# A change to a kernel

A Trainium2 kernel in raw Bass. Each change is traced through the code before it is run; then its result is given, and at the end why.

## The inputs

From the reference program:

~~~python
D_MODEL = 1024
BATCH = 1
SEQ = 512
DEPTH = 2
DEC_BATCH = 1
DEC_SEQ = 64
PAST_LEN = 512
CHUNK = 64
N_A_LAYERS = DEPTH // 2
N_B_LAYERS = DEPTH - N_A_LAYERS
M_HEADS = 8
M_DV = D_MODEL // M_HEADS
M_DK = M_DV // 2
M_IN = 2 * M_HEADS * M_DK + 2 * D_MODEL + 2 * M_HEADS
A_HEADS = 8
A_DH = D_MODEL // (2 * A_HEADS)
N_BUCKETS = 32
MAX_DISTANCE = 128
Q_BLOCK = 128
D_FF = -(-8 * D_MODEL // (3 * 256)) * 256
EPS = 1e-6
NEG_BIG = -1e30
kernel_name = 'yoco_mlstm_diffattn_stream_step'
_drawn_inputs = setup_inputs
def setup_inputs(seed: int = 0) -> dict:
    key = jax.random.key(seed)
    ks = jax.random.split(key, 40)
    def nrm(k, shape, scale):
        return jax.random.normal(k, shape, jnp.float32) * scale
    def gain(k, shape):
        return 1.0 + nrm(k, shape, 0.02)
    fan = D_MODEL ** -0.5
    b_in = nrm(ks[12], (N_A_LAYERS, M_HEADS), 0.1)
    b_f = jnp.linspace(3.0, 6.0, M_HEADS, dtype=jnp.float32)[None, :] + nrm(ks[13], (N_A_LAYERS, M_HEADS), 0.1)
    return {
        'x_prompt': nrm(ks[0], (BATCH, SEQ, D_MODEL), 1.0),
        'x_sample': nrm(ks[1], (DEC_BATCH, DEC_SEQ, D_MODEL), 1.0),
        'c_prompt': nrm(ks[2], (BATCH, D_MODEL), 1.0),
        'c_sample': nrm(ks[3], (DEC_BATCH, D_MODEL), 1.0),
        'state_mlstm_C': nrm(ks[4], (N_A_LAYERS, DEC_BATCH, M_HEADS, M_DK, M_DV), 0.1),
        'state_mlstm_n': nrm(ks[5], (N_A_LAYERS, DEC_BATCH, M_HEADS, M_DK), 0.1),
        'state_mlstm_m': jax.random.uniform(ks[6], (N_A_LAYERS, DEC_BATCH, M_HEADS), jnp.float32, 0.0, 2.0),
        'cache_k': nrm(ks[7], (DEC_BATCH, PAST_LEN, A_HEADS, 2, A_DH), 1.0),
        'cache_v': nrm(ks[8], (DEC_BATCH, PAST_LEN, A_HEADS, 2 * A_DH), 1.0),
        'ada_w': nrm(ks[9], (DEPTH, D_MODEL, 6 * D_MODEL), 0.5 * fan),
        'ada_b': nrm(ks[10], (DEPTH, 6 * D_MODEL), 0.02),
        'norm_g': gain(ks[11], (DEPTH, 2, D_MODEL)),
        'mlstm_w_in': nrm(ks[14], (N_A_LAYERS, D_MODEL, M_IN), fan),
        'mlstm_b_gates': jnp.concatenate([b_in, b_f], axis=-1),
        'mlstm_head_g': gain(ks[15], (N_A_LAYERS, M_HEADS, M_DV)),
        'mlstm_w_out': nrm(ks[16], (N_A_LAYERS, D_MODEL, D_MODEL), fan),
        'kv_norm_g': gain(ks[17], (D_MODEL,)),
        'w_k': nrm(ks[18], (D_MODEL, D_MODEL), fan),
        'w_v': nrm(ks[19], (D_MODEL, D_MODEL), fan),
        'k_norm_g': gain(ks[20], (A_DH,)),
        'attn_w_q': nrm(ks[21], (N_B_LAYERS, D_MODEL, D_MODEL), fan),
        'q_norm_g': gain(ks[22], (N_B_LAYERS, A_DH)),
        'attn_lambda': nrm(ks[23], (N_B_LAYERS, 4, A_DH), 0.1),
        'attn_head_g': gain(ks[24], (N_B_LAYERS, 2 * A_DH)),
        'attn_w_o': nrm(ks[25], (N_B_LAYERS, D_MODEL, D_MODEL), fan),
        'rel_bias': nrm(ks[26], (N_BUCKETS, A_HEADS), 0.5),
        'ffn_w_gate': nrm(ks[27], (DEPTH, D_MODEL, D_FF), fan),
        'ffn_w_up': nrm(ks[28], (DEPTH, D_MODEL, D_FF), fan),
        'ffn_w_down': nrm(ks[29], (DEPTH, D_FF, D_MODEL), D_FF ** -0.5),
    }
def setup_inputs(seed=0):
    import zlib
    import numpy as np
    out = dict(_drawn_inputs(seed))
    spreads = {}
    factors = {'mlstm_head_g': 8.0,
     'kv_norm_g': 2.85,
     'k_norm_g': 2.943,
     'q_norm_g': 8.0,
     'attn_head_g': 99.202,
     'cache_v': 35.438}
    for name, (base, spread) in spreads.items():
        noise = np.random.default_rng([zlib.crc32(name.encode()), seed]).standard_normal(out[name].shape)
        drawn = base * np.exp(spread * noise) if base else spread * noise
        out[name] = __import__('jax').numpy.asarray(drawn.astype(out[name].dtype))
    for name, factor in factors.items():
        out[name] = (out[name] * factor).astype(out[name].dtype)
    return out
~~~

## The kernel

This version passes the check below. Parts that the changes do not touch are left out, as marked.

~~~python
import math
from contextlib import ExitStack
import numpy as np
import concourse.bass as bass
from concourse import mybir
F32 = mybir.dt.float32
F32R = mybir.dt.float32r
ALU = mybir.AluOpType
ACT = mybir.ActivationFunctionType
AX = mybir.AxisListType
P = 128
D = 1024
KT = D // P
TP, TS = 512, 64
T = TP + TS
HT = T // 2
PH = TP - HT
TW = T + 2
TT = 5
H = 8
DK = 64
# ... lines 22 to 64 left out
        self.eng, self.sem, self.n, self.turns = eng, sem, 0, 0
# ... lines 66 to 68 left out
    def wait(self, but=0):
        self.eng.wait_ge(self.sem, self.turns + (self.n - but))
def loop(eng, count, body, steps=None, per_turn=0):
# ... lines 72 to 81 left out
        steps.n, steps.turns = start + per_turn * count, 0
def build(nc, x_in, cond, consts, small, oh_line, table, w_stream, w_down, ada_w, c0n_in, kcache, vcache,
          line_dram, y_out, cp_out, cs_out, m_out, k_out, vp_out, vs_out):
    with ExitStack() as ctx:
        sem = lambda name: ctx.enter_context(nc.semaphore(name))
        psum = ctx.enter_context(nc.psum_tensor("psum", [P, 8, 512], F32))
        base = -(-nc.sbuf_base // 32) * 32
        top = [base]
        def at(name, shape, offset, dt=F32):
# ... lines 91 to 132 left out
        qk = at("qk", [P, 8, T], off)
        kw = at("kw", [P, TT, H, DK], off + 8 * T * 4)
        vm = at("vm", [P, TT, H, 130], off + (8 * T + TT * H * DK) * 4)
        assert (8 * T + TT * H * (DK + 130)) * 4 <= 2 * FH * T * 4
        long_rows = at("long_rows", [H, 4, T], buf_at[1])
        qw = at("qw", [P, 4, TW], buf_at[1] + 4 * TW * 4)
        dec = at("dec", [P, H, TW], buf_at[1] + half_act)
# ... lines 140 to 161 left out
        bias_s = at("bias_s", [P, 2, T], qn_off + 12 * T)
        bias_p = [at(f"bias_p{s}", [P, 512], off) for s, off in enumerate((ring_at, o1))]
        kc_sb = [at(f"kc_sb{s}", [P, PAST], off + 2048) for s, off in enumerate((ring_at, o1))]
        vc_sb = [at(f"vc_sb{s}", [P, 4, P], off + 4096) for s, off in enumerate((ring_at, o1))]
        sc = at("sc", [P, 3, 1024], o1 + 6144)
        atr = at("atr", [P, 2, 512], o1 + 18432)
        selr = at("selr", [P, 2, DK], o1 + 22528)
        q_sb = at("q_sb", [P, 2, T], o1 + 23040)
        zq, yq, tq = (at(f"q_norm{n}", [P, T], o1 + 23040 + (8 + 4 * n) * T) for n in range(3))
        spare = o1 + 2 * half_act - TW * 4
        spare_at = spare // 32 * 32
        skip = (spare - spare_at) // 4
        assert spare_at >= o1 + 23040 + 20 * T
        o_late = [at(f"o_late{h}", [P, T], key_at[h]) for h in range(4, H)]
        o_place = [at("o_early", [P, T], key_at[0])] * 2 + [at("o_third", [P, T], key_at[2]), o_late[0]] + o_late
        early_hi = [at("early_hi0", [P, skip + T], spare_at, F32R)[:, skip:skip + T]]
        early_hi += [at(f"early_hi{h}", [P, T], values_at + (h - 1) * T * 4, F32R) for h in range(1, 4)]
        early_lo = [at(f"early_lo{h}", [P, T], key_at[n], F32R) for h, n in enumerate((1, 3, 0, 2))]
        ident = cst[:, C_ID:C_ID + P]
        one_col = cst[:, C_ONE:C_ONE + 1]
        cs_in = tmp[:, 5, 0:2 * KT].rearrange("p (k g) -> p k g", g=2)
        cs_tiles = [cst[:, C_HEAD:C_HEAD + P].rearrange("p (k c) -> p k c", c=32),
                    cst[:, C_MEAN + 32:C_MEAN + P].rearrange("p (k c) -> p k c", c=32),
                    cs_last[:, :].unsqueeze(1)]
        cs_col = lambda k: cs_tiles[0][:, k, :] if k < 4 else cs_tiles[1][:, k - 4, :] if k < 7 else cs_last[:, :]
        mean_sq = cst[:, C_MEAN:C_MEAN + 1].broadcast_to([P, P])
        LAMC, VEC = tiny[:, 0:1], tiny[:, 1:2]
        halves = lambda bank, lo=0, n=HT: psum[:, bank:bank + 2, lo:lo + n]
        as2 = lambda ap: ap.rearrange("p (a b) -> p a b", a=2)
        def head_part(part, h, c0=0, c1=T):
            return (early_hi, early_lo)[part][h][:, c0:c1] if h < 4 else act[BUF[A_O]][part][:, h, c0:c1]
        cond_ready, params_ready, line_in = sem("cond_ready"), sem("params_ready"), sem("line_in")
        x_in_sem = [sem(f"x_in{c}") for c in range(4)]
        mod_first = sem("mod_first")
        line_stored, line_done, line_mm = sem("line_stored"), sem("line_done"), sem("line_mm")
        line_back, line_spread = sem("line_back"), sem("line_spread")
        ada_first_in = [sem(f"ada_first_in{g}") for g in range(ADA_START // 2)]
# ... lines 199 to 204 stand in the diff
        unit_done = sem("unit_done")
        evac = [sem(f"evac{s}") for s in range(2)]
        v_tail, v_tail_lo, samples_ready = sem("v_tail"), sem("v_tail_lo"), sem("samples_ready")
        sq_ready, acc_done, ms_ready, ms_read, y0_ready, rstd_ready = (
            sem(n) for n in ("sq_ready", "acc_done", "ms_ready", "ms_read", "y0_ready", "rstd_ready"))
        hi_ready = [sem(f"hi_ready{a}") for a in range(7)]
        lo_ready = [sem(f"lo_ready{a}") for a in range(7)]
        waited = sem("waited")
        dve_step, act_step, pool_step = sem("dve_step"), sem("act_step"), sem("pool_step")
        sg_ready, hf_ready, hhi_ready, hid_ready = (
            sem(n) for n in ("sg_ready", "hf_ready", "hhi_ready", "hid_ready"))
        absf_ready, log_ready, rows_ready, floor_ready, c0n_loaded, m_stored = (
            sem(n) for n in ("absf_ready", "log_ready", "rows_ready", "floor_ready", "c0n_loaded", "m_stored"))
        c_zero = sem("c_zero")
        rows_stored, dec_masked, dec_ready, qw_ready = (
            sem(n) for n in ("rows_stored", "dec_masked", "dec_ready", "qw_ready"))
        rows_in = [sem(f"rows_in{g}") for g in range(2)]
        vones, acol_mm, wnew_ready, ktr_ready, kw_ready = (
            sem(n) for n in ("vones", "acol_mm", "wnew_ready", "ktr_ready", "kw_ready"))
        s_ready, p_ready, state_mm, state_out, state_stored = (
            sem(n) for n in ("s_ready", "p_ready", "state_mm", "state_out", "state_stored"))
        den_read, ssq_ready, z_ready, fy_ready, f_ready, hn_act, hn_dve, turned, vn_ready = (
            sem(n) for n in ("den_read", "ssq_ready", "z_ready", "fy_ready", "f_ready", "hn_act", "hn_dve", "turned", "vn_ready"))
        ksq_ready, kms_ready, ky_ready, kz_ready, k_ready = (
            sem(n) for n in ("ksq_ready", "kms_ready", "ky_ready", "kz_ready", "k_ready"))
        rcol_ready, kv_stored, mask_ready = sem("rcol_ready"), sem("kv_stored"), sem("mask_ready")
        lam_dot, lam_exp, xr_ready = sem("lam_dot"), sem("lam_exp"), sem("xr_ready")
        q_half_mm, q_half_read = sem("q_half_mm"), sem("q_half_read")
        diag_ready, wexp_ready, pv_done = sem("diag_ready"), sem("wexp_ready"), sem("pv_done")
        stream_in = [sem(f"stream_in{s}") for s in range(2)]
        sc_mm, scored, exped, weighted, at_mm, at_ready, av_done = (
            sem(n) for n in ("sc_mm", "scored", "exped", "weighted", "at_mm", "at_ready", "av_done"))
        o_out, osq_ready, oms_ready, oz_ready, oy_ready, ov_ready = (
            sem(n) for n in ("o_out", "osq_ready", "oms_ready", "oz_ready", "oy_ready", "ov_ready"))
        o_half_mm, o_half_read, o_done, o_x = sem("o_half_mm"), sem("o_half_read"), sem("o_done"), sem("o_x")
        y_stored = sem("y_stored")
        first_gate = sem("first_gate")
# ... lines 242 to 245 left out
            if name in SUM_NO:
                return w_sum4[:, :, :] if name == "S4" else w_sum[:, SUM_NO[name] - 1]
            tiles = raw[:, (d + int(name[1]) - 1) % 2, :].rearrange("p (k c) -> p k c", c=P)
            return tiles[:, int(name[2]) - 1:2 * MK:2, :]
        def product_used(eng, hf, g):
            n, j = divmod(g, 7)
            if j < 6:
                eng.wait_ge(ring_used, 24 * hf + 6 * n + j + 1)
            else:
                eng.wait_ge(unit_done, U_FFN1 + hf * FFN_HALF + 2 * FH + 2 * n + 2)
        def ring_free(eng, hf, g):
            if g >= 4:
                product_used(eng, hf, g - 4)
            else:
                eng.wait_ge(unit_done, U_FFN1 + hf * FFN_HALF + 2 * FH - (g < 2))
        R_IG, R_F, R_T, R_B, R_A, R_MU, R_NEG, R_W = range(8)
        R_FLOOR = R_T
        short_rows = tmp[0:H, 0:4, :]
        row = lambda r, c0=0, c1=T: (short_rows if r < R_A else long_rows)[:, r % 4, c0:c1]
        acol = tiny[:, 8:48].rearrange("p (t h) -> p t h", h=H)
        wnew = tiny[:, 48:88].rearrange("p (t h) -> p t h", h=H)
        ssq, den5, z5, y5, t5, f5 = (tiny[:, c:c + TT] for c in (88, 93, 98, 103, 108, 113))
        floor = tmp[:, 3, 128:168].rearrange("p (t h) -> p t h", h=H)
        keep = tmp[:, 3, 168:184].rearrange("p (a j) -> p a j", j=4)
        ends = tmp[0:H, 4, 0:40].rearrange("p (t h) -> p t h", h=H)
        wend = tmp[0:H, 4, 40:44]
        tmp_at = c0n_at - 6 * T * 4
        samples = [at(f"samples{n}", [P, KT, P], off, F32R) for n, off in enumerate((tmp_at + (4 * T + 64) * 4, c0n_at))]
        cp_sb = [at("cp_sb", [P, 2, 129], tail_at[3]), tmp[:, 3, 184:442].rearrange("p (q e) -> p q e", q=2)]
        pbuf, sg = tmp[:, 0:2, :], tmp[:, 4:6, :]
        hn = [tmp[:, 2, j * P:(j + 1) * P] for j in range(4)] + [tmp[0:TS, 3, 0:P]]
        hv = rstd
        rcol = tiny[:, 120:125]
        zcol, ycol, tcol = tiny[:, 125:130], tiny[:, 130:135], tiny[:, 135:140]
        mx, nmx, den, rec = (tiny[:, c:c + 6].rearrange("p (g c) -> p g c", c=2) for c in (140, 146, 152, 158))
        lam4 = tiny[:, 164:168]
        EPSC = tiny[:, 170:171]
# ... lines 283 to 289 stand in the diff
        by_unit = lambda ap: ap.rearrange("p (u c) -> p u c", c=32)
        block = ctx.enter_context(nc.Block())
        def wait_evac(eng, u0, i=0):
            if u0 // 2 > 0:
                eng.wait_ge(evac[u0 % 2], i + u0 // 2)
        def separate(eng):
            eng.sem_inc(waited, 1)
        @block.sync
        def _(sp):
            def load_unit(u0, i=0):
                src, blocks = (w_down, FH) if is_down(u0) else (w_stream, KT)
                if u0 >= 2:
                    sp.wait_ge(lo_split, i * 2 + (u0 - 1))
                sp.dma_start(raw[:, u0 % 2, 0:blocks * P], src[i * 2 + stream_index(u0)]).then_inc(raw_in[u0 % 2], 16)
            def load_ada(n0, i=0):
                p = (n0 - ADA_START) // 2
                if p >= 1:
                    sp.wait_ge(ada_mv, i + p)
                sp.dma_start(ada_ring[:, n0 % 2].rearrange("p k c -> p (k c)"), ada_w[i * 2 + n0]).then_inc(ada_in[n0 % 2], 16)
            def load_quad(q, parts):
                if q == 0:
                    sp.wait_ge(unit_done, U_OUT + 8)
                else:
                    sp.wait_ge(quad_mv, q)
                for j in parts:
                    sp.dma_start(ada_quad[:, j].rearrange("p k c -> p (k c)"), ada_w[ADA_QUADS + 4 * q + j]).then_inc(quad_in, 16)
            def load_pairs(u0, pairs, ada0=None):
                def pair(i):
                    for j in range(2):
                        load_unit(u0 + j, i)
                        if ada0 is not None:
                            load_ada(ada0 + j, i)
                loop(sp, pairs, pair)
            sp.dma_start(cs_in, cond).then_inc(cond_ready, 16)
            sp.dma_start(oh_sb[:, :], oh_line).then_inc(line_in, 16)
            sp.dma_start(tab_sb[:, :], table).then_inc(line_in, 16)
            for c in range(4):
# ... lines 327 to 343 left out
            for a in range(2):
                if a == 0:
                    sp.wait_ge(c_zero, 1)
                sp.dma_start(c0n[a * DK:(a + 1) * DK, :, a, :], c0n_in[:, a::2, :]).then_inc(c0n_loaded, 16)
# ... lines 348 to 350 left out
            def load_rows(h):
                if h == 0:
                    sp.wait_ge(rows_stored, 32)
                    sp.wait_ge(line_stored, 16)
                    sp.dma_start(m_out, row(R_MU, TP - 1)).then_inc(m_stored, 16)
                a, p = h % 2, h // 2
                sp.dma_start(dec[:, h, 0:T], line_dram[h, 1:2, 0:T].broadcast_to([P, T])).then_inc(rows_in[h // 4], 16)
                sp.dma_start(qw[a * DK:(a + 1) * DK, p, P:T], line_dram[h, 2:3, P:T].broadcast_to([DK, T - P])).then_inc(rows_in[h // 4], 16)
# ... lines 359 to 543 left out
        def _(pe):
            mm = pe.matmul
            def project(u0, i, parts, nk=KT, shift=0, ready=None, bank=None, k0=0, k1=None, weights=None, free=None):
# ... lines 547 to 555 left out
                for k in range(k0, nk if k1 is None else k1):
                    if ready:
                        pe.wait_ge(ready[0], ready[1] + k)
                    for n, (wp, ap) in enumerate(SPLIT3):
                        for half in range(2):
                            n_cols = HT + 2 * (half and shift)
                            last = mm(psum[:, b + half, 0:n_cols], weights[wp][:, k, :],
# ... lines 563 to 566 left out
            def matvec(rows, w, done):
                for k in range(KT):
                    for j in range(4):
                        r = slice(32 * j, 32 * j + 32)
                        last = mm(by_unit(rows[r]), cs_col(k), w(k)[:, :, r], start=(k == 0), stop=(k == KT - 1))
                last.then_inc(done, 1)
            def modulate(p):
                for half in range(2):
                    pe.wait_ge(ada_in[half], 16 * (p + 1))
                matvec(pair_rows(p), lambda k: ada_ring[:, :, k, :], ada_mv)
# ... lines 577 to 580 left out
            def project_values(u0, a, tails, ada0=None, between=None, free=None, banks=(range(TT), range(TT))):
                parts, pairs = act[BUF[a]], samples[tails // 2]
                for nh in range(2):
                    for kp in range(4):
# ... lines 585 to 587 left out
                        for kk in range(2):
                            k = 2 * kp + kk
                            for tt in range(TT):
# ... lines 591 to 602 left out
                                for n, (wp, ap) in enumerate(products):
                                    w = w_parts[s][wp][:, 4 * kk:4 * kk + 4].rearrange("p k c -> p (k c)")
                                    tokens = pairs[:, k, :] if ap == 2 else parts[ap][:, k, t0:t0 + P]
                                    last = mm(psum[:, banks[nh][tt], :], tokens, w,
                                              start=(k == 0 and n == 0), stop=(k == KT - 1 and n == len(products) - 1))
                        last.then_inc(unit_done, 1)
                        if ada0 is not None and kp % 2 == 1:
                            modulate(ada0 + 2 * nh + kp // 2)
                        if between is not None:
                            between(4 * nh + kp)
            def norm_sums(n):
                pe.wait_ge(acc_done, 8 * n + 8)
                for half in range(2):
                    last = mm(psum[:, 6 + half, 0:HT], mean_sq,
# ... lines 617 to 619 left out
            for half in range(2):
                n = LINE // 2
                mm(psum[0:H, 2 + half, 0:n], tab_sb[:, :], oh_sb[:, half * n:(half + 1) * n],
# ... lines 623 to 644 left out
            pe.wait_ge(mod_first, KT)
            project(U_Q + 1, 0, act[0], weights=w_q1)
            modulate(0)
            for p in range(1, 4):
                project(U_Q + 2 * p, 0, act[0])
                project(U_Q + 2 * p + 1, 0, act[0])
                modulate(p)
            def columns():
                pe.wait_ge(floor_ready, 1)
                for r, c in ((R_A, 0), (R_FLOOR, 40)):
                    for tt in range(TT):
                        n = P if tt < 4 else TS
                        pe.transpose(psum[0:n, 6, c + 8 * tt:c + 8 * tt + 8], row(r, tt * P, tt * P + n), ident[0:H, 0:H])
                pe.wait_ge(diag_ready, 1)
                mm(psum[:, 6, 80:120], one_col[0:H].broadcast_to([H, P]), ends, start=True, stop=True)
                for h in range(H):
                    o, c = DK * (h % 2), 120 + 4 * (h // 2)
                    last = mm(psum[o:o + DK, 6, c:c + 4], ident[0:H, h:h + 1].broadcast_to([H, DK]), wend, start=True, stop=True)
                last.then_inc(acol_mm, 1)
            def turn_keys(tt):
                if tt >= TT:
                    return
                n = P if tt < 4 else TS
                if tt == 0:
                    pe.wait_ge(wexp_ready, 1)
                    pe.wait_ge(evac[0], 5)
                    pe.wait_ge(evac[1], 4)
                else:
                    pe.wait_ge(kw_ready, tt)
                for f in range(4):
                    last = pe.transpose(psum[0:n, 6, f * P:(f + 1) * P], qk[:, 4 + f, tt * P:tt * P + n], ident)
                last.then_inc(ktr_ready, 1)
            columns()
            project_values(U_V, A_IN, 0, ada0=4, between=turn_keys)
            pe.wait_ge(v_tail, 2)
            pe.wait_ge(vones, 1)
            pe.wait_ge(kw_ready, TT)
# ... lines 682 to 694 stand in the diff
                    pe.wait_ge(state_out, p)
                for j in range(TT):
                    n = P if j < 4 else TS
                    b, c = (3, TS + 129 * j) if j < 3 else (4, P + 129 * (j - 3))
                    for a in range(2):
                        last = mm(psum[a * DK:(a + 1) * DK, b, c:c + 129], kw[0:n, j, 2 * p + a, :], vm[0:n, j, 2 * p + a, 0:129],
                                  start=True, stop=True)
                last.then_inc(state_mm, 1)
            def core_values(h):
                a, p = h % 2, h // 2
                pe.wait_ge(p_ready, h + 1)
                pe.wait_ge(state_out, p + 1)
                pe.wait_ge(qw_ready, p + 1)
# ... lines 708 to 713 stand in the diff
                        mm(out_tile(j), qw[:, p, j * P:j * P + n], c_sb[j - 1][:, a, :] if j < 4 else c0n[:, p, a, :], start=True, stop=False)
                    last = mm(out_tile(j), pbuf[:, h % 2, j * P:j * P + n], vm[:, j, h, 0:129], start=(j == 0), stop=True)
                last.then_inc(pv_done, 1)
            def core_turn(h):
                pe.wait_ge(hn_act, h + 1)
                pe.wait_ge(hn_dve, h + 1)
                for j in range(4):
                    pe.transpose(psum[:, 6, j * P:(j + 1) * P], hn[j], ident)
                pe.transpose(psum[:, 7, 0:TS], hn[4], ident[0:TS, 0:TS]).then_inc(turned, 1)
# ... lines 723 to 729 stand in the diff
                if h >= 1:
                    core_turn(h - 1)
                project(U_O + h, 0, act[0], bank=0, k0=6)
                if h % 2 == 0:
# ... lines 734 to 741 stand in the diff
            project(U_OUT, 0, act[1], ready=(lo_ready[A_HN], 1), k0=5, k1=KT - 1)
            project(U_OUT + 1, 0, act[1], k1=2)
            project(U_OUT, 0, act[1], ready=(lo_ready[A_HN], 1), k0=KT - 1)
            project(U_OUT + 1, 0, act[1], k0=2)
            pe.wait_ge(mod_ready, 2)
            modulate(12)
            for p in range(1, 4):
                project(U_OUT + 2 * p, 0, act[1])
                project(U_OUT + 2 * p + 1, 0, act[1])
                modulate(12 + p)
            def mixed(j, ap, k):
                even, odd = 2 * k, 2 * k + 1
                return (hid[ap][:, even, 0:HT],
                        hid[ap][:, odd, 0:HT],
                        hid[0][:, even, HT:T] if ap else mix_hi[:, 2, k],
                        hid[1][:, even, HT:T] if ap else mix_hi[:, 3, k],
                        (mix_lo if ap else mix_hi)[:, 0, k],
                        (mix_lo if ap else mix_hi)[:, 1, k],
                        hid[ap][:, odd, HT:T])[j]
            def out_pair(hf, n):
                d, tiles = U_FFN1 + hf * FFN_HALF + 2 * FH + 2 * n, FH * (2 + hf)
                b0, b1, b2 = ((4, 5, 6), (7, 0, 1))[n % 2]
                read = 32 * hf + 8 * n
                def product(j, bank, stop=True):
                    g = 7 * n + j
                    pe.wait_ge(ring_lo, 28 * hf + g + 1)
                    for k in range(MK):
                        for i, (wp, ap) in enumerate(SPLIT3):
                            last = mm(psum[:, bank, 0:HT], w_ring[:, (g + 2) % 4, wp, k, :], mixed(j, ap, k),
                                      start=(k == 0 and i == 0), stop=(stop and k == MK - 1 and i == 2))
                    return last
                def last_tile(j, half, bank, start=False):
                    for i, (wp, ap) in enumerate(SPLIT3):
                        last = mm(psum[:, bank, 0:HT], w_last[j][:, wp, :], hid[ap][:, 2 * MK, half * HT:(half + 1) * HT],
                                  start=(start and i == 0), stop=(i == 2))
                    return last
                if n >= 2:
# ... lines 779 to 854 left out
            def head_sums(c0, i=0):
# ... lines 856 to 861 left out
                for half in range(2):
                    last = mm(psum[:, 6 + half, 0:HT], cst[:, C_BLK:C_BLK + P], ksq[:, half * HT:(half + 1) * HT],
                              start=True, stop=True)
                last.then_inc(kms_ready, 1)
            def att_scores(g):
# ... lines 867 to 877 left out
                if qt < 4:
                    nk = (qt + 1) * P
                    for c in range(2):
                        r = slice(DK * c, DK * c + DK)
                        last = mm(psum[:, b + c, 0:nk], q_sb[r, h % 2, qt * P:(qt + 1) * P], kt_sb[h][r, 0:nk], start=True, stop=True)
                else:
                    for c in range(2):
                        r = slice(DK * c, DK * c + DK)
                        q = q_sb[r, h % 2, TP:T]
                        mm(psum[r, b, 0:HT], q, kc_sb[h % 2][r, 0:HT], start=True, stop=True)
                        mm(psum[r, b + 1, 0:PAST - HT], q, kc_sb[h % 2][r, HT:PAST], start=True, stop=True)
                        last = mm(psum[r, b + 1, PAST - HT:HT], q, kt_sb[h][r, TP:T], start=True, stop=True)
# ... lines 890 to 895 left out
            for tt in range(TT):
                t0 = min(tt * P, T - P)
                last = mm(psum[:, 4, tt:tt + 1], tmp[:, 1, t0:t0 + P], cst[:, C_MEAN:C_MEAN + 1], start=True, stop=True)
            last = mm(psum[0:TS, 4, 4:5], tmp[:, 1, TP:T], cst[:, C_MEAN:C_MEAN + 1], start=True, stop=True)
# ... lines 900 to 924 left out
            def query_part(n, i0, i1):
# ... lines 926 to 934 left out
                for i in range(i0, i1):
# ... lines 936 to 938 left out
                    last = mm(psum[:, 7, 0:n_cols], w_parts[u % 2][wp][:, j // 3, :],
# ... lines 940 to 944 left out
            def query_sums(n):
# ... lines 946 to 949 left out
                mm(psum[:, 6, :], cst[:, C_BLK:C_BLK + P], ksq[:, 0:TP], start=True, stop=True)
            def query_sums_sample(n, late=False):
                if n >= 2:
                    pe.wait_ge(at_ready, 5 * n - 6 + late)
                mm(psum[:, 4, 384:448], cst[:, C_BLK:C_BLK + P], ksq[:, TP:T], start=True, stop=True).then_inc(kms_ready, 1)
            def att_turn(g):
# ... lines 956 to 971 left out
                else:
                    for kt in range(5):
                        n = P if kt < 4 else TS
                        last = mm(psum[0:n, 4, kt * DK:(kt + 1) * DK], p[:, kt * P:kt * P + n], selr[:, h % 2, :],
                                  start=True, stop=True)
                last.then_inc(at_mm, 1)
            def att_values(g):
# ... lines 979 to 984 left out
                if qt < 4:
                    for kt in range(qt + 1):
                        last = mm(psum[:, 5, qt * P:(qt + 1) * P], v_sb[h // 4][:, kt, h % 4 * P:(h % 4 + 1) * P],
                                  atr[:, g % 2, kt * P:(kt + 1) * P], start=(kt == 0), stop=(kt == qt))
                else:
                    for kt in range(5):
                        n = P if kt < 4 else TS
                        w = vc_sb[h % 2][:, kt, :] if kt < 4 else v_sb[h // 4][0:TS, 4, h % 4 * P:(h % 4 + 1) * P]
                        last = mm(psum[:, 4, 448:512], w, atr[0:n, g % 2, kt * DK:(kt + 1) * DK], start=(kt == 0), stop=(kt == 4))
                last.then_inc(av_done, 1)
            def att_sums(h):
# ... lines 996 to 999 left out
                mm(psum[:, 6, :], mean_sq, tmp[:, 0, 0:TP], start=True, stop=True)
            def att_sums_sample(h, late=False):
                pe.wait_ge(o_out, h + 1)
                pe.wait_ge(at_ready, min(5 * H, 5 * h + 6 + late))
                mm(psum[:, 4, 448:512], mean_sq, tmp[:, 0, TP:T], start=True, stop=True).then_inc(oms_ready, 1)
            def out_part(f):
# ... lines 1006 to 1015 left out
                for k in range(4):
                    for i, (wp, ap) in enumerate(SPLIT3):
                        last = mm(psum[:, 7 if n < 3 else c, 0:HT], w_parts[u % 2][wp][:, 4 * j + k, :],
# ... lines 1019 to 1024 left out
            def out_tile(n, j, k, bank, start, last_k=False):
                u, part = U_AO + n, OUT_PARTS[n][1]
                for i, (wp, ap) in enumerate(SPLIT3):
                    for half in range(2):
                        last = mm(psum[:, bank + half, 0:HT], w_parts[u % 2][wp][:, 4 * j + k, :],
# ... lines 1030 to 1090 left out
        def _(sa):
            steps = Steps(sa, act_step)
            af = sa.activation
            grp = ((0, 0, TP), (1, TP, T))
# ... lines 1095 to 1142 left out
            for m in range(8):
                u = U_Q + m
                sa.wait_ge(unit_done, u + 1)
                af(as2(qk[:, m, :]), halves(2 * (u % 2)), ACT.Copy, scale=1.0 if m < 4 else DK ** -0.5).then_inc(evac[u % 2], 1)
# ... lines 1147 to 1166 left out
            def decay(g):
                sa.wait_ge(dec_masked, g + 1)
                for h in range(4 * g, 4 * g + 4):
                    for j in range(TT):
                        n = P if j < 4 else TS
                        e = dec[0:n, h, j * P:j * P + n]
# ... lines 1173 to 1175 left out
            af(samples[0][:, :, 0:TS], act[0][0][:, :, TP:T].bitcast(F32), ACT.Copy).then_inc(samples_ready, 1)
# ... lines 1177 to 1201 left out
            for h in range(H + 1):
# ... lines 1203 to 1218 left out
                if h == H - 1:
                    sa.wait_ge(state_out, 4)
                    for a in range(2):
                        r = slice(a * DK, (a + 1) * DK)
# ... lines 1223 to 1326 left out
            af(samples[1][:, :, 0:TS], act[BUF[A_KV]][0][:, :, TP:T].bitcast(F32), ACT.Copy).then_inc(samples_ready, 1)
# ... lines 1328 to 1346 left out
            def query_z(n):
                sa.wait_ge(kms_ready, H + n + 1)
                sa.wait_ge(k_ready, H + n)
                af(zq[:, TP:T], psum[:, 4, 384:448], ACT.Identity, bias=EPSC)
                af(zq[:, 0:TP], psum[:, 6, :], ACT.Identity, bias=EPSC).then_inc(kz_ready, 1)
# ... lines 1352 to 1367 left out
            def att_by_key(g):
# ... lines 1369 to 1372 left out
                n = (qt + 1) * P if qt < 4 else 4 * DK
                last = af(atr[:, g % 2, 0:n], psum[:, 4, 0:n], ACT.Copy)
                if qt == 4:
                    last = af(atr[0:TS, g % 2, n:n + DK], psum[0:TS, 4, n:n + DK], ACT.Copy)
                last.then_inc(at_ready, 1)
            def out_sample(h):
# ... lines 1379 to 1381 left out
                af(tmp[:, 5, TP:T], psum[:, 4, 448:512], ACT.Copy)
            def out_prompt(h):
                af(tmp[:, 5, 0:TP], psum[:, 5, :], ACT.Copy).then_inc(o_out, 1)
# ... lines 1385 to 1388 left out
            def z_sample(h):
# ... lines 1390 to 1392 left out
                af(tmp[:, 1, TP:T], psum[:, 4, 448:512], ACT.Identity, bias=EPSC, scale=D / P)
            def z_prompt(h):
                af(tmp[:, 1, 0:TP], psum[:, 6, :], ACT.Identity, bias=EPSC, scale=D / P).then_inc(oz_ready, 1)
# ... lines 1396 to 1438 left out
                if (p, s) in hi_at:
                    head_hi(hi_at[p, s])
            att_by_key(5 * H - 2)
            att_by_key(5 * H - 1)
            out_sample(H - 1)
            out_prompt(H - 1)
            head_hi(H - 2)
            z_sample(H - 1)
            z_prompt(H - 1)
            head_guess(H - 1)
            head_hi(H - 1)
            shift_hi(A_FFN1, LAYER + SH_B)
            feed(U_AO, N_FFN1, [(A_FFN1, gain_of(3))], ready=o_x)
            norm_guess(N_FFN1)
            sa.wait_ge(kv_stored, 192)
            hidden_mixed(0)
            sa.wait_ge(unit_done, U_FFN1 + FFN_HALF)
            hidden_mixed(1)
            for n in range(KT // 2):
                sa.wait_ge(block_read, 32 + 8 * n + 7)
                sa.dma_start(y_out[:, 2 * n + 1], x[:, 2 * n + 1, :]).then_inc(y_stored, 16)
                sa.dma_start(y_out[:, 2 * n, 0:HT], x[:, 2 * n, 0:HT]).then_inc(y_stored, 16)
                sa.wait_ge(block_read, 32 + 8 * n + 8)
                sa.dma_start(y_out[:, 2 * n, HT:T], x[:, 2 * n, HT:T]).then_inc(y_stored, 16)
            sa.wait_ge(m_stored, 16)
            sa.wait_ge(state_stored, 128)
            sa.wait_ge(y_stored, 16 * (3 * KT // 2))
        @block.vector
        def _(ve):
            steps = Steps(ve, dve_step)
            grp = ((0, 0, TP), (1, TP, T))
            parts3 = ((0, 0, HT, 0), (1, 0, PH, 0), (1, PH, HT, 1))
            tt_, ts_, stt = ve.tensor_tensor, ve.tensor_scalar, ve.scalar_tensor_tensor
            def set_gain(n, c):
                return stt(out=gain[:, n], in0=mod[:, 8 * c:8 * c + 8, :], scalar=1.0,
                           in1=sml[:, S_NG + 16 * n:S_NG + 16 * n + 16].rearrange("p (m g) -> p m g", g=2),
                           op0=ALU.add, op1=ALU.mult)
            def modulation(n0, n1, done, norm=None):
# ... lines 1477 to 1484 stand in the diff
                    steps(last)
                    steps.wait()
                    last = set_gain(*norm)
                last.then_inc(mod_ready, 1)
                ve.wait_ge(mod_ready, done)
            def modulation_four(q, i=0):
                ve.wait_ge(quad_mv, i + (q + 1))
                ve.transpose(quad_cols, quad_rows).then_inc(quad_free, 1)
                ve.wait_ge(quad_free, i + (q + 2))
                n0 = ADA_QUADS + 4 * q
                tt_(mod[:, bass.ds(i * 4 + n0, 4), :], by_unit(quad_cols)[:, :, 0:2],
                    sml[:, bass.ds(i * 8 + (S_ADAB + 2 * n0), 8)].rearrange("p (m g) -> p m g", g=2), ALU.add).then_inc(quad_mod, 1)
            def newton(y, z, t, out):
                steps(tt_(t, y, y, ALU.mult))
                steps.wait()
                steps(stt(out=t, in0=t, scalar=-0.5, in1=z, op0=ALU.mult, op1=ALU.mult))
                steps.wait()
                return stt(out=out, in0=t, scalar=1.5, in1=y, op0=ALU.add, op1=ALU.mult)
            def norm_rstd(n):
                ve.wait_ge(ms_ready, n + 1 + (n > N_KV))
                ts_(as2(tmp[:, 2, :]), halves(6), EPS, None, ALU.add).then_inc(ms_read, 1)
                ve.wait_ge(ms_read, n + 1 + (n > N_KV))
                ve.wait_ge(y0_ready, n + 1 + (n > N_KV))
                newton(rstd[:, :], tmp[:, 2, :], tmp[:, 3, :], rstd[:, :]).then_inc(rstd_ready, 1)
                ve.wait_ge(rstd_ready, n + 1)
            def acc_clear(sums=0):
                if sums:
                    ve.wait_ge(ms_ready, sums)
                steps(ve.memset(tmp[:, 1, :], 0.0))
                steps.wait()
            def acc_tile(n, m0, i=0):
                ve.wait_ge(sq_ready, i * 2 + (8 * n + m0 + 1))
                if 8 * n + m0 > 0:
                    ve.wait_ge(acc_done, i * 2 + (8 * n + m0))
                sq = tmp[:, (0, 3, 4)[m0 % 3] if n == N_IN else 0, :]
                tt_(tmp[:, 1, :], tmp[:, 1, :], sq, ALU.add).then_inc(acc_done, 1)
            def shift_lo(a, c):
# ... lines 1522 to 1626 left out
            for c0, c1 in ((0, TP), (TP, T)):
# ... lines 1628 to 1632 left out
            for c0, c1, m0 in ((0, TP, 0.0), (TP, T, sml[0:H, S_M0:S_M0 + 1])):
# ... lines 1634 to 1639 left out
            steps(ts_(row(R_W, TP), row(R_NEG, TP), sml[0:H, S_M0:S_M0 + 1], None, ALU.add))
            steps.wait()
            tt_(row(R_MU), row(R_MU), row(R_B), ALU.add).then_inc(rows_ready, 1)
            ve.tensor_copy(samples[0][:, :, TS:P], act[0][1][:, :, TP:T].bitcast(F32)).then_inc(samples_ready, 1)
# ... lines 1644 to 1656 left out
            steps(ts_(qgs, sml[:, S_QG:S_QG + 1], DK ** -0.5, None, ALU.mult))
# ... lines 1658 to 1661 left out
            steps(ve.memset(tmp[TS:P, 0:2, TP:T], 0.0))
            steps(tt_(ends[:, 0:4], row(R_NEG, 0, TP).rearrange("p (t c) -> p t c", c=P)[:, :, P - 1:P].broadcast_to([H, 4, H]),
                      ident[0:H, 0:H].unsqueeze(1).broadcast_to([H, 4, H]), ALU.mult))
            steps(ts_(ends[:, 4], ident[0:H, 0:H], row(R_NEG, T - 1), None, ALU.mult))
            steps(ve.tensor_copy(wend[:, 0:3], row(R_W, P, TP).rearrange("p (t c) -> p t c", c=P)[:, :, P - 1]))
# ... lines 1667 to 1679 left out
            def weigh_keys(tt):
                n = P if tt < 4 else TS
                ve.wait_ge(ktr_ready, tt + 1)
                tt_(kw[0:n, tt], psum[0:n, 6, :].rearrange("p (h d) -> p h d", h=H),
                    wnew[0:n, tt].unsqueeze(2).broadcast_to([n, H, DK]), ALU.mult).then_inc(kw_ready, 1)
            def mask(g):
                ve.wait_ge(rows_in[g], 128)
                hs = slice(4 * g, 4 * g + 4)
                for h in range(4 * g, 4 * g + 4):
                    e = dec[:, h, 0:TP].rearrange("p (j c) -> p j c", c=P)
                    tt_(e, e, cst[:, C_CAUSAL:C_CAUSAL + P].unsqueeze(1).broadcast_to([P, 4, P]), ALU.add)
                last = tt_(dec[0:TS, hs, TP:T], dec[0:TS, hs, TP:T],
                           cst[0:TS, C_CAUSAL:C_CAUSAL + TS].unsqueeze(1).broadcast_to([TS, 4, TS]), ALU.add)
                last.then_inc(dec_masked, 1)
                for p in range(2 * g, 2 * g + 2):
                    tt_(qw[:, p, P:T], qw[:, p, P:T], qk[:, p, P:T], ALU.mult).then_inc(qw_ready, 1)
            for tt in range(3):
                weigh_keys(tt)
            mixer_values(0)
            for tt in range(3, TT):
                weigh_keys(tt)
            mask(0)
            mask(1)
            mixer_values(1)
            def core_den(h):
                ve.wait_ge(pv_done, h + 1)
                steps(ve.tensor_copy(den5[:, 0:3], psum[:, 6, P:3 * 129:129]))
                steps(ve.tensor_copy(den5[:, 3:4], psum[:, 7, P:129]))
                ve.tensor_copy(den5[0:TS, 4:5], psum[0:TS, 7, 129 + P:258]).then_inc(den_read, 1)
                steps.wait()
                ve.wait_ge(den_read, h + 1)
                steps(stt(out=t5, in0=den5, scalar=-1.0, in1=den5, op0=ALU.mult, op1=ALU.max))
                steps.wait()
                steps(stt(out=t5, in0=t5, scalar=1e18, in1=floor[:, :, h], op0=ALU.min, op1=ALU.max))
                steps.wait()
                steps(stt(out=t5, in0=t5, scalar=EPS, in1=t5, op0=ALU.mult, op1=ALU.mult))
                ve.wait_ge(ssq_ready, h + 1)
                steps.wait()
                steps(stt(out=z5, in0=ssq, scalar=1.0 / P, in1=t5, op0=ALU.mult, op1=ALU.add))
                steps.wait()
                ts_(z5, z5, 1e-36, None, ALU.max).then_inc(z_ready, 1)
                ve.wait_ge(z_ready, h + 1)
                ve.wait_ge(fy_ready, h + 1)
                newton(y5, z5, t5, f5).then_inc(f_ready, 1)
            def core_norm(h):
                ve.wait_ge(f_ready, h + 1)
                ts_(hn[3], psum[:, 7, 0:P], f5[:, 3:4], None, ALU.mult)
                ts_(hn[4], psum[0:TS, 7, 129:129 + P], f5[0:TS, 4:5], None, ALU.mult).then_inc(hn_dve, 1)
# ... lines 1728 to 1735 stand in the diff
                add = lambda j: psum[:, 3, TS + 129 * j:TS + 129 * j + 129] if j < 3 else psum[:, 4, P:P + 129]
                for a, r in halves2:
                    steps(ve.tensor_copy(c_sb[0][r, a, :], add(0)[r]))
                if p == 0:
                    ve.wait_ge(c0n_loaded, 32)
                for a, r in halves2:
                    steps(stt(out=cs_sb[p // 2][r, p % 2, :], in0=c0n[r, p, a, :], scalar=keep[r, p, 3:4], in1=psum[r, 4, P + 129:P + 258],
                              op0=ALU.mult, op1=ALU.add))
                for j in range(1, 4):
                    for a, r in halves2:
                        steps.wait(but=0 if (j, a) == (3, 1) else 3 if j == 1 else 1)
                        last = stt(out=c_sb[j][r, a, :] if j < 3 else cp_sb[p // 2][r, p % 2, :], in0=c_sb[j - 1][r, a, :],
                                   scalar=keep[r, p, j - 1:j], in1=add(j)[r], op0=ALU.mult, op1=ALU.add)
                        if (j, a) < (3, 1):
                            steps(last)
                last.then_inc(state_out, 1)
            def core_gate(h):
                u = U_O + h
                ve.wait_ge(turned, h + 1)
                ve.wait_ge(evac[u % 2], u // 2 + 1)
                for c0, c1, src in ((0, TP, psum[:, 6, :]), (TP, T, psum[:, 7, 0:TS])):
                    last = stt(out=hv[:, c0:c1], in0=src, scalar=sml[:, S_MHG + h:S_MHG + h + 1], in1=sg[:, h % 2, c0:c1],
                               op0=ALU.mult, op1=ALU.mult)
                last.then_inc(vn_ready, 1)
            def gated_lo(h):
                ve.wait_ge(vn_ready, h + 1)
                ve.wait_ge(hi_ready[A_HN], h + 1)
                tt_(act[1][1][:, h, 0:T], hv[:, :], act[1][0][:, h, 0:T].bitcast(F32), ALU.subtract).then_inc(lo_ready[A_HN], 1)
            modulation(16, 32, 1)
            for h in range(H + 1):
                if h >= 1:
                    core_den(h - 1)
                    core_norm(h - 1)
                if h < H:
                    core_weight(h)
                    if h % 2 == 0:
                        core_state(h // 2)
                if h >= 1:
# ... lines 1774 to 1846 left out
            ve.tensor_copy(samples[1][:, :, TS:P], act[BUF[A_KV]][1][:, :, TP:T].bitcast(F32)).then_inc(samples_ready, 1)
# ... lines 1848 to 1894 left out
            def att_weight(g):
# ... lines 1896 to 1907 left out
                else:
                    ts_(selr[:, h % 2, :], cst[:, C_SEL2:C_SEL2 + DK], r[:, 0:1], VEC, ALU.mult, ALU.mult).then_inc(weighted, 1)
# ... lines 1910 to 2169 left out
_OUTS = {"y": (P, KT, T), "cp": (DK, H * 129), "cs": (DK, H * 129), "m": (H, TS + 1), "k": (P, H, T), "vp": (P, 4, D), "vs": (TS, D)}
def kernel(**inputs):
# ... lines 2172 to 2183 left out
    vp = vp.transpose(1, 0, 2).reshape(TP, H, P)
    vs = vs.reshape(TS, H, P)
    cp, cs = (c.reshape(DK, H, 129).transpose(1, 0, 2) for c in (cp, cs))
    return (y[None, :TP], y[None, TP:],
            cp[None, None, :, :, 0:P], cp[None, None, :, :, P], m[None, None, :, 0], k[None, :TP], vp[None],
            cs[None, None, :, :, 0:P], cs[None, None, :, :, P], m[None, None, :, TS], k[None, TP:], vs[None])
~~~

## The check

Each version is built for the chip and then run in the instruction-level simulator with its race detector on. The run must end, and the outputs must be finite and agree with the reference within bounds. A version can fail by a data race, a semaphore race, a deadlock, NaN or inf, wrong values, a read of memory that it has not written, or a refusal by the build. The simulator fills memory that was never written with NaN and refuses most reads of bytes that still belong to an earlier tile.

## Change 1, to the kernel above

~~~diff
--- before.py
+++ after.py
@@ -199,6 +199,7 @@
         ada_in = [sem(f"ada_in{s}") for s in range(2)]
         first_mv, xm_ready, cs_zero, ada_mv = (sem(n) for n in ("first_mv", "xm_ready", "cs_zero", "ada_mv"))
         silu_ready, mod_ready = sem("silu_ready"), sem("mod_ready")
+        rows_turned = sem("rows_turned")
         quad_in, quad_mv, quad_free, quad_mod = (sem(n) for n in ("quad_in", "quad_mv", "quad_free", "quad_mod"))
         raw_in = [sem(f"raw_in{s}") for s in range(2)]
         hi_split, lo_split = sem("hi_split"), sem("lo_split")
@@ -283,7 +284,8 @@
         qgs, ahg = tiny[:, 168:169], tiny[:, 169:170]
         shift_sb = tiny[:, 172:176].rearrange("p (s g) -> p s g", g=2)
         first_rows = lambda g: psum[:, 4 + g % 4, 0:64]
-        pair_rows = lambda p, n=1: psum[:, 5, 64 * (p % 8):64 * (p % 8) + 64 * n]
+        late_rows = [psum[:, 7, 258 + 64 * n:322 + 64 * n] for n in range(3)] + [psum[:, 6, 387:451]]
+        pair_rows = lambda p: late_rows[p - 8] if 8 <= p < 12 else psum[:, 5, 64 * (p % 8):64 * (p % 8) + 64]
         quad_rows = psum[:, 4, 0:4 * 32]
         first_cols = [tmp[:, 5, 64 * c:64 * c + 64] for c in (1, 2)]
         quad_cols = tmp[:, 0, 0:4 * 32]
@@ -682,13 +684,17 @@
             wait_evac(pe, U_O)
             wait_evac(pe, U_O + 1)
             out_tile = lambda j: psum[:, 6, 129 * j:129 * j + 129] if j < 3 else psum[:, 7, 0:129] if j == 3 else psum[0:TS, 7, 129:258]
-            def core_scores(h):
-                o = DK * (h % 2)
-                q, k = qk[o:o + DK, h // 2], qk[o:o + DK, 4 + h // 2]
-                pe.wait_ge(p_ready, h)
+            def core_scores(p):
+                q, k = ([qk[a * DK:(a + 1) * DK, n + p] for a in range(2)] for n in (0, 4))
+                if p == 0:
+                    pe.wait_ge(rows_turned, 1)
+                pe.wait_ge(p_ready, 2 * p)
                 for j in range(4):
-                    mm(psum[:, 2, j * P:(j + 1) * P], k[:, j * P:(j + 1) * P], q[:, j * P:(j + 1) * P], start=True, stop=True)
-                mm(psum[0:TS, 3, 0:TS], k[:, TP:T], q[:, TP:T], start=True, stop=True).then_inc(s_ready, 1)
+                    for a in range(2):
+                        mm(psum[:, (2, 5)[a], j * P:(j + 1) * P], k[a][:, j * P:(j + 1) * P], q[a][:, j * P:(j + 1) * P], start=True, stop=True)
+                for a in range(2):
+                    last = mm(psum[0:TS, 3 + a, 0:TS], k[a][:, TP:T], q[a][:, TP:T], start=True, stop=True)
+                last.then_inc(s_ready, 2)
             def core_state(p):
                 if p >= 1:
                     pe.wait_ge(p_ready, 2 * p)
@@ -708,6 +714,8 @@
                 pe.wait_ge(vn_ready, h)
                 if h == 0:
                     pe.wait_ge(c0n_loaded, 32)
+                if h % 2 == 1:
+                    modulate(8 + h // 2)
                 for j in range(TT):
                     n = P if j < 4 else TS
                     if j > 0:
@@ -723,7 +731,7 @@
             for h in range(H):
                 if h % 2 == 0:
                     core_state(h // 2)
-                core_scores(h)
+                    core_scores(h // 2)
                 if h >= 1:
                     pe.wait_ge(evac[(U_O + h - 1) % 2], (U_O + h - 1) // 2 + 1)
                 project(U_O + h, 0, act[0], bank=0, k1=6)
@@ -734,8 +742,6 @@
                     pe.wait_ge(state_out, h // 2 + 1)
                 if h == 1:
                     pe.wait_ge(mod_ready, 1)
-                if h % 2 == 1:
-                    modulate(8 + h // 2)
                 core_values(h)
             project(U_OUT, 0, act[1], ready=(lo_ready[A_HN], 1), k1=5)
             core_turn(H - 1)
@@ -1477,8 +1483,13 @@
                 p, units = (n0 - ADA_START) // 2, n1 - n0
                 cols = rstd[:, 0:32 * units]
                 ve.wait_ge(ada_mv, p + units // 2)
-                steps(ve.transpose(cols, pair_rows(p, units // 2)))
-                steps.wait()
+                if p == 8:
+                    for c, n, rows in ((0, 192, psum[:, 7, 258:450]), (192, 64, late_rows[3])):
+                        steps(ve.transpose(cols[:, c:c + n], rows))
+                    steps.wait()
+                else:
+                    ve.transpose(cols, psum[:, 5, 64 * (p % 8):64 * (p % 8) + 32 * units]).then_inc(rows_turned, 1)
+                    ve.wait_ge(rows_turned, 1 if p == 0 else 2)
                 last = tt_(mod[:, n0:n1, :], by_unit(cols)[:, :, 0:2],
                            sml[:, S_ADAB + 2 * n0:S_ADAB + 2 * n1].rearrange("p (m g) -> p m g", g=2), ALU.add)
                 if norm:
@@ -1728,8 +1739,8 @@
             def core_weight(h):
                 ve.wait_ge(s_ready, h + 1)
                 ve.wait_ge(dec_ready, h + 1)
-                tt_(pbuf[:, h % 2, 0:TP], psum[:, 2, :], dec[:, h, 0:TP], ALU.mult)
-                tt_(pbuf[0:TS, h % 2, TP:T], psum[0:TS, 3, 0:TS], dec[0:TS, h, TP:T], ALU.mult).then_inc(p_ready, 1)
+                tt_(pbuf[:, h % 2, 0:TP], psum[:, (2, 5)[h % 2], :], dec[:, h, 0:TP], ALU.mult)
+                tt_(pbuf[0:TS, h % 2, TP:T], psum[0:TS, 3 + h % 2, 0:TS], dec[0:TS, h, TP:T], ALU.mult).then_inc(p_ready, 1)
             def core_state(p):
                 ve.wait_ge(state_mm, p + 1)
                 halves2 = [(a, slice(a * DK, (a + 1) * DK)) for a in range(2)]
~~~

### Trace

1. The diff, in order.
   - Adds semaphore `rows_turned`.
   - `pair_rows(p)` for p = 8 to 11 moves from bank 5 to `late_rows`: bank 7 columns 258:322, 322:386, 386:450, then bank 6 columns 387:451.
   - `core_scores` now takes a pair: banks 2 and 5 for the prompt, 3 and 4 (0:64) for the sample, one increment of 2 on `s_ready`, and a wait on `rows_turned` at p = 0.
   - `modulate(8 + h // 2)` moves into `core_values`, after its waits.
   - The call to `core_scores` becomes one per even h.
   - DVE `modulation`: for p == 8 two transposes (192 and 64 columns); otherwise one from bank 5 that increments `rows_turned`.
   - `core_weight` reads bank 2 or 5, and 3 or 4.

2. Does `s_ready` still count? Head 0 needs 1 and head 1 needs 2; `core_scores(0)` gives 2. Heads 2 and 3 need 3 and 4; p = 1 gives 4. Heads 6 and 7 need 7 and 8; p = 3 gives 8. The increment sits on the last matmul, and the Trainium skill's TensorE page states that matmuls complete in program order, so both heads' scores are in PSUM.

3. Are scores overwritten early? `core_scores(p)` waits `p_ready` 2p, so both heads of the former pair have been read. At p = 1 that is 2, given by `core_weight(1)`. At p = 3 it is 6. The DVE reaches `core_weight(2p-1)` with no need for later scores, so no cycle arises.

4. Bank 4 holds sample scores at 0:64 and state tiles at 128:386. Can the PE write scores there while DVE `core_state(p)` reads the bank? PE order is `core_state(p)`, `core_scores(p)`. DVE order is `core_weight(2p)`, then `core_state(p)`. `core_weight(2p)` waits for the pair's whole score group, so the DVE reads the state after the score writes. The next PE state writes wait `p_ready` 2p + 2 and `state_out`. Closed. Within the score matmuls, the two row tiles a = 0 and 1 go to different banks (2 against 5, 3 against 4).

5. Bank 5 held the rows of pairs 0 to 7, 64 columns each, 512 in all. DVE `modulation(16, 32, 1)` covers 16 units, waits for 8 pairs if p is 0, transposes 512 columns and increments `rows_turned` to 1. PE waits for 1 before the first scores. The call stands before the DVE loop and depends on pairs 0 to 7 only, issued in earlier projections. No cycle. `modulate(12)` to `modulate(15)` write bank 5 at 256:512, behind `mod_ready` 2 and, through `core_values(7)`, `p_ready` 8.

6. Shapes for p == 8. The calls take pairs 8 to 11, 8 units, 256 columns. Bank 7 gives 450 - 258 = 192, bank 6 gives 64. A 32 by 32 block transpose keeps blocks in place, so `cols` 0:192 and 192:256 have the right order. The DVE may read PSUM.

7. Does `start` in `matvec` harm output tiles? `modulate(8)` in `core_values(1)` runs before the out tiles. Tile 3 has `start=True, stop=False` and then its adding matmul; no other start in bank 7 comes between. Tile 4's start clears bits, not data, so finished rows at 258 upward survive. The wait `vn_ready, h` means the DVE has read the previous turned tiles, and `hn_act` and `hn_dve` in `core_turn(h-1)` cover the values. Closed for pairs 8 to 10.

8. Who else writes `late_rows`? Bank 7: out tiles 0:258 and `core_turn` 0:64, neither reaching 258. Bank 6: out tiles 0:387, but `core_turn` writes `psum[:, 6, j * P:(j + 1) * P]` for j = 0 to 3, so columns 384:512 for j = 3. That covers 387:451. Pair 11 is written in `core_values(7)`, since 8 + 7 // 2 = 11. `core_turn(6)` comes before it at h = 7, harmless. `core_turn(7)` comes after the loop: `project(U_OUT, ..., k1=5)`, `core_turn(H - 1)`. Its transpose of `hn[3]` replaces the rows of pair 11.

9. Can the DVE read pair 11 before that? The p == 8 modulation waits `ada_mv` 12, met only by `modulate(11)` inside `core_values(7)`. `core_turn(7)` waits `hn_act` 8 and `hn_dve` 8; the latter comes from `core_norm(7)`. In the printed DVE loop at h = 8, `core_den(7)` is followed directly by `core_norm(7)` with no modulation before or between. The call itself is in left-out lines, either in the tail of iteration 7 or after `core_norm(7)`.

10. Case after `core_gate(7)`, the natural one, since `cols` is `rstd`, which is also `hv`, read by `gated_lo`. `core_gate(7)` waits `turned` 8, so `core_turn(7)` has finished, and the DVE reads transposed head values in place of pair 11. PE's `mod_ready` 2 wait comes after `core_turn(7)` and protects nothing here. The access is ordered through `turned`, so no race appears; units 38 and 39 of `mod` become finite wrong numbers. Whatever those units scale or shift, the outputs that follow are off.

11. Case in the tail of iteration 7: the DVE would transpose out of banks 7 and 6 as soon as `ada_mv` is 12, while PE goes straight on to the out tiles of head 7 in those banks with no wait. The PSUM page of the Trainium skill calls that a collision at any address in the same bank and quadrant. A call between `core_norm(7)` and `core_gate(7)` would race with `core_turn(7)`. No placement that the printed lines allow is clean.

12. Forecast. Counts, scores and bank 5 hold. The fault is pair 11 in bank 6 columns 387:451, under `core_turn(7)`. With the modulation after the last gate it is certain on every schedule and gives finite wrong modulation; a race is the second possibility, depending on the unprinted place of the call.

Verdict before the run: it gives wrong values (chance of passing: 8 in 100).

### Result

The version failed with a data race.

~~~text
PsumBankConflict: PSUM bank conflict (core 0): PE WRITE(psum) and the earlier PE WRITE(psum) both use PSUM bank 4, partitions 0-31, and nothing orders them: the earlier instruction is PE instruction #1220 and engine PE is only synchronized with PE instructions through #1211. PSUM collision: two Tensor Engine matmuls from different row tiles (stationary operands at SBUF partitions 0 and 64, tiling mode 64x64) write the same PSUM bank quadrant (partitions 0-63 and 0-63) without ordering. The PE array runs different row tiles of one tiling mode concurrently; on trn2 this is NRT error 1004 (PSUM_COLLISION) at 4 or more fp32 columns per matmul and silently wrong sums at 1-2 columns.
Prior Instruction I-2823 :  PE Matmult out=[dt.float32@psum_set+2305:[[4096, 64], [1, 129]]] in=[dt.float32@vm_80_set+4160:[[5200, 64], [1, 129]], dt.float32@kw_79_set+2048:[[2560, 64], [1, 64]]] start_tensor_calc=True stop_tensor_calc=True tile_size=(64, 64) tile_position=(0, 0) 
Current Instruction I-2836 :  PE Matmult out=[dt.float32@psum_set+2048:[[4096, 64], [1, 64]]] in=[dt.float32@qk_78_set+295424:[[4608, 64], [1, 64]], dt.float32@qk_78_set+297728:[[4608, 64], [1, 64]]] start_tensor_calc=True stop_tensor_calc=True tile_size=(64, 64) tile_position=(64, 0)  update:S[s_ready]+=2
~~~

## Trying a fix

Instruction I-2823 writes `psum` at 2305 = 4 * 512 + 257, the j = 4 tile of `core_state`, from `kw` row tile 0. Instruction I-2836 writes at 2048, bank 4 column 0, the a = 1 sample scores from row tile 64. Both use 64x64 tiles and partitions 0-63, with only queue order between them. The new bank `3 + a` set this off. Each bank needs one row tile in that mode. Using `4 - a` puts row tile 0 beside that state tile and row tile 64 in bank 3, whose state tiles contract 128 rows; `core_weight` must match. Separately, step 8 found pair 11 under `core_turn(7)` in bank 6. Bank 4 columns 387:451 lie past the state tiles' end, 386, and `state_out` 4 and `p_ready` 8 guard that write.

~~~diff
--- before.py
+++ after.py
@@ -285,5 +285,5 @@
         shift_sb = tiny[:, 172:176].rearrange("p (s g) -> p s g", g=2)
         first_rows = lambda g: psum[:, 4 + g % 4, 0:64]
-        late_rows = [psum[:, 7, 258 + 64 * n:322 + 64 * n] for n in range(3)] + [psum[:, 6, 387:451]]
+        late_rows = [psum[:, 7, 258 + 64 * n:322 + 64 * n] for n in range(3)] + [psum[:, 4, 387:451]]
         pair_rows = lambda p: late_rows[p - 8] if 8 <= p < 12 else psum[:, 5, 64 * (p % 8):64 * (p % 8) + 64]
         quad_rows = psum[:, 4, 0:4 * 32]
@@ -694,5 +694,5 @@
                         mm(psum[:, (2, 5)[a], j * P:(j + 1) * P], k[a][:, j * P:(j + 1) * P], q[a][:, j * P:(j + 1) * P], start=True, stop=True)
                 for a in range(2):
-                    last = mm(psum[0:TS, 3 + a, 0:TS], k[a][:, TP:T], q[a][:, TP:T], start=True, stop=True)
+                    last = mm(psum[0:TS, 4 - a, 0:TS], k[a][:, TP:T], q[a][:, TP:T], start=True, stop=True)
                 last.then_inc(s_ready, 2)
             def core_state(p):
@@ -1741,5 +1741,5 @@
                 ve.wait_ge(dec_ready, h + 1)
                 tt_(pbuf[:, h % 2, 0:TP], psum[:, (2, 5)[h % 2], :], dec[:, h, 0:TP], ALU.mult)
-                tt_(pbuf[0:TS, h % 2, TP:T], psum[0:TS, 3 + h % 2, 0:TS], dec[0:TS, h, TP:T], ALU.mult).then_inc(p_ready, 1)
+                tt_(pbuf[0:TS, h % 2, TP:T], psum[0:TS, 4 - h % 2, 0:TS], dec[0:TS, h, TP:T], ALU.mult).then_inc(p_ready, 1)
             def core_state(p):
                 ve.wait_ge(state_mm, p + 1)
~~~

In bank 4 both 64x64 writers now use row tile 0, and bank 3 has row tile 64 only beside full-row tiles. Producer and reader swap together, so no count changes. Pair 11 survives the last head's transposes, and the later bank 4 rows stand behind `mod_ready` 2. The remaining risk is the unprinted place of the p == 8 modulation: before `core_gate(7)` it would still meet PE writes in bank 7. After that gate, which is likely, the run should pass. Chance of passing: 76 in 100.

The patched version passed the check.

The run confirms that the version passes with this patch (not run on a chip). It cures the collision and gives up no overlap and no part of the change. "Each bank needs one row tile in that mode" is too strong: PE could instead wait on `state_mm` before the a = 1 sample scores. The pair 11 hunk was not tested alone, so its need is not proven; the forecast guessed at the unprinted place of the p == 8 modulation.

## Why change 1 failed

The rule is in the message and in the Trainium skill's PSUM page: different row tiles of one tiling mode may not write one bank and quadrant at once, and software must order them. Before the change, the sample scores of both heads went to bank 3, whose state tiles (j < 3) use all 128 rows, so bank 4 held no row tile at partition 64.

The message calls such a collision harmful. Here, however, the state matmul for a = 1, eight prompt matmuls and one sample matmul stand between the pair, and matmuls start in program order. Whether these two would overlap on a chip is not settled (not run).

The trace in hindsight. Step 4 went wrong. It asked about bank 4 only between PE and DVE, then closed with "the two row tiles a = 0 and 1 go to different banks (2 against 5, 3 against 4)". That clause is true, but it compares score matmuls only with each other and assumes that the state matmuls just ahead on the same queue cannot clash. `n = P if j < 4 else TS` with `kw[0:n, ...]`, and b = 4 for j = 3 and 4, showed a row tile at partition 0 in bank 4. Step 12 carried the error forward with "Counts, scores and bank 5 hold": the score writes did not hold. Its "The fault is pair 11" left out the fault that the run reported.

Steps 8 to 10 found that pair 11 in bank 6, columns 387:451, lies under `core_turn(7)`, which writes 384:512. The overlap is real by the code, but its effect was not run, and step 12 called it certain only for a modulation call after the last gate, whose place is not printed. The patched version does not have it, with pair 11 in `psum[:, 4, 387:451]`.

To carry over. When matmuls with stationary operands of 64 rows or fewer move to another PSUM bank, list the start partition, output bank and quadrant of the neighbouring matmuls on the PE queue too, including the short last tile of a loop. Two different row tiles of one tiling mode that write one bank and quadrant need a wait or an explicit drain between them, or different banks or quadrants.
